# A change to a kernel

A Trainium2 kernel in raw Bass. Each change is traced through the code before it is run; then its result is given, and at the end why.

## The inputs

From the reference program:

~~~python
D_MODEL = 1024
BATCH = 1
SEQ = 1024
DEPTH = 1
HEAD_DIM = 64
GRID_W = 64
N_MEM = 256
NA_HEADS = 6
NA_WIN_ROWS = 8
NA_WIN_COLS = 16
ML_HEADS = 4
ML_CHUNK = 64
GDN_HEADS = 6
GDN_CHUNK = 64
CONV_K = 5
N_DIR = 2
XA_HEADS = 4
XA_HEAD_DIM = D_MODEL // XA_HEADS
D_FF = 4 * D_MODEL
NA_WIDTH = NA_HEADS * HEAD_DIM
ML_WIDTH = ML_HEADS * HEAD_DIM
GDN_WIDTH = GDN_HEADS * HEAD_DIM
D_MIX = NA_WIDTH + ML_WIDTH + GDN_WIDTH
EPS = 1e-6
IN_SIZES = (NA_WIDTH, NA_WIDTH, NA_WIDTH,
            ML_WIDTH, ML_WIDTH, ML_WIDTH, ML_WIDTH, N_DIR * ML_HEADS, N_DIR * ML_HEADS,
            GDN_WIDTH, GDN_WIDTH, GDN_WIDTH, GDN_WIDTH, N_DIR * GDN_HEADS, N_DIR * GDN_HEADS)
IN_OFFSETS = tuple(int(o) for o in np.cumsum(IN_SIZES)[:-1])
P_IN = int(sum(IN_SIZES))
CHUNK = 64
Q_BLOCK = 128
PLE_DIM = 256
FOX_HEADS = 8
FOX_HEAD_DIM = 64
FOX_WIDTH = FOX_HEADS * FOX_HEAD_DIM
RWKV_HEADS = 8
RWKV_HEAD_DIM = 64
RWKV_WIDTH = RWKV_HEADS * RWKV_HEAD_DIM
DECAY_LORA = 64
def setup_inputs(seed=0):
    out = dict(first_inputs(seed))
    for name, value in second_inputs(seed + 1).items():
        if name != "x":
            out[name + "_2"] = value
    return out
def setup_inputs(seed=0):
    import zlib
    import numpy as np
    out = dict(_drawn_inputs(seed))
    spreads = {}
    factors = {'na_rel_bias': 6.281,
     'ml_i_bias': 5.462,
     'norm_xa_w': 4.864,
     'norm_mem_w': 3.556,
     'k_k_2': 2.744,
     'gn_g_2': 4.445,
     'gn_b_2': 23.249,
     'g_ple_2': 200.0,
     'g_ffn_2': 3.393,
     'conv_b_2': 3.298,
     'p_2': 8.0,
     'w_ple_gate_2': 8.0,
     'w_ple_up_2': 8.0}
    for name, (base, spread) in spreads.items():
        noise = np.random.default_rng([zlib.crc32(name.encode()), seed]).standard_normal(out[name].shape)
        drawn = base * np.exp(spread * noise) if base else spread * noise
        out[name] = jnp.asarray(drawn.astype(out[name].dtype))
    for name, factor in factors.items():
        out[name] = (out[name] * factor).astype(out[name].dtype)
    return out
~~~

## The kernel

This version passes the check below. Parts that the changes do not touch are left out, as marked.

~~~python
import math
from contextlib import ExitStack
import numpy as np
import concourse.bass as bass
from concourse import mybir
F32 = mybir.dt.float32
F32R = mybir.dt.float32r
ALU = mybir.AluOpType
ACT = mybir.ActivationFunctionType
AX = mybir.AxisListType
T = 1024
LEVELS = [2, 4, 8, 16, 32]
def constants():
# ... lines 14 to 16 left out
    out, at, col = [], {}, 0
# ... lines 18 to 21 left out
        at[name] = (col, a.shape[1])
# ... lines 23 to 39 left out
    c0 = np.clip(c - 8, 0, 48)
    win = (np.arange(64)[None, :] >= c0[:, None]) & (np.arange(64)[None, :] < c0[:, None] + 16)
# ... lines 42 to 55 left out
def param_columns():
    at, col = {}, 0
    for n, w in PARAM_NAMES + [("gq", 1), ("gk", 1), ("gates", 5), ("gdn_a", 12), ("gdn_dt", 12)]:
        at[n] = col
        col += w
    return at, col
def weight_order():
    def cols(name, c0, n, r0=0, nk=8, w=256):
# ... lines 64 to 72 stand in the diff
    for g in range(17):
        if g < 16:
            yield from cols("w_ff1", 256 * g, 256)
        if g:
            yield from cols("w_ff2", 0, 1024, r0=256 * (g - 1), nk=2, w=1024)
    for c0, n in ((0, 1024), (1024, 512), (1536, 128), (1544, 1792), (3336, 2048)):
        yield from cols("w_in_2", c0, n)
# ... lines 80 to 82 left out
    yield from cols("w_out_2", 0, 1024)
    for g in range(12):
        if g < 11:
            yield from cols("w_up_2", 256 * g, 256)
            yield from cols("w_up_2", 2816 + 256 * g, 256)
        if g:
            yield from cols("w_down_2", 0, 1024, r0=256 * (g - 1), nk=2, w=1024)
# ... lines 90 to 95 left out
    def up(self):
        self.n += 1
        return self.sem, self.step
    def at(self, i):
        return self.sem, (self.base + i + 1) * self.step
    def last(self):
        return self.sem, self.n * self.step
class Banks:
# ... lines 104 to 106 left out
    def take(self, key, ring):
        at = self.spot.get(ring, 0)
        self.spot[ring] = at + 1
        b = ring[at % len(ring)]
        assert key not in self.of, key
        self.of[key] = (b, self.turn[b])
        self.turn[b] += 1
        return self.ps[:, b, :]
    def __getitem__(self, key):
        return self.ps[:, self.of[key][0], :]
    def pair(self, key):
        b = self.of[key][0]
        return self.ps[:, b:b + 2, :]
    def room(self, key):
        b, n = self.of[key]
        return self.free[b], n
    def fill(self, key):
        return self.full[self.of[key][0]], 1
    def filled(self, key):
        b, n = self.of[key]
        return self.full[b], n + 1
    def empty(self, key):
        return self.free[self.of[key][0]], 1
# ... lines 130 to 132 left out
class Tile:
    def __init__(self, key, j, nk, b, m, half, f, hf, a, first, last):
        self.key, self.seg, self.j, self.nk, self.b, self.m = key, key[0], j, nk, b, m
        self.half, self.f, self.hf, self.a, self.first, self.last = half, f, hf, a, first, last
# ... lines 137 to 165 left out
def program(nc, D, out, S):
    cat = constants()[1]
    pat, pn = param_columns()
    pe, ve, ac, po, sp = nc.tensor, nc.vector, nc.scalar, nc.gpsimd, nc.sync
    with ExitStack() as ctx:
# ... lines 171 to 174 left out
        def sig(name, step=1):
            n, of = over[step].pop() if over[step] else (0, sem(name))
            sigs.append(Sig(of, step))
            sigs[-1].n = sigs[-1].base = sigs[-1].covered = n
            return sigs[-1]
        def dma_sig(name):
            return sig(name, 16)
# ... lines 182 to 192 left out
        WR = [place(f"wraw{i}", 4152 + 2048 * i, 2048) for i in range(2)]
        WH = [place(f"whi{i}", 8248 + 2048 * i, 2048, F32R) for i in range(2)]
        WL = [place(f"wlo{i}", 12344 + 2048 * i, 2048, F32R) for i in range(2)]
# ... lines 196 to 209 left out
        def hp(k, n=8):
            return HH[:, k * T:(k + 1) * T], HH[:, (n + k) * T:(n + k + 1) * T]
# ... lines 212 to 220 left out
        def PC(name, k=0, p0=0, p1=128):
            return PB[p0:p1, pat[name] + k:pat[name] + k + 1]
# ... lines 223 to 231 left out
        bk = Banks(PS, [sem(f"bank_filled{b}") for b in range(8)], [sem(f"bank_emptied{b}") for b in range(8)])
        RING, SUM0, SUM1 = (0, 1, 2, 3, 4, 5), (6,), (7,)
        s_wld = [sem(f"weights_loaded{i}") for i in range(2)]
        s_whi, s_wlo = sem("weights_high_part"), sem("weights_low_part")
        vo, ao, go = sig("vector_own_step"), sig("scalar_own_step"), sig("pool_own_step")
# ... lines 237 to 239 left out
        sq, ss, sa = sig("squared"), sig("squares_summed"), sig("squares_added")
        rln, rst = sig("root_log"), sig("root_done")
        rn, rhi, rlo, rlop = sig("normed"), sig("normed_high"), sig("normed_low_vector"), sig("normed_low_pool")
        lhi, llo = sig("part_high"), sig("part_low")
        lp = [dma_sig(f"part_in{i}") for i in range(4)]
        def next_phase():
            for s in sigs:
                if s.step == 16 and s.covered < s.n:
                    sp.wait_ge(*s.last())
                    s.covered = s.n
            nc.all_engine_barrier()
            for s in sigs:
                s.base = s.n
            bk.of.clear()
        order = list(weight_order())
# ... lines 255 to 260 stand in the diff
            w_at[0] += 1
            return j
        def wview(t, j):
            nk, n = order[j][2], order[j][4]
            return t[j % 2][:, 0:nk * n].rearrange("p (k c) -> p k c", k=nk)
        def sp_load(e, upto):
            while loaded[0] < min(upto, len(order)):
                j = loaded[0]
                loaded[0] += 1
# ... lines 270 to 283 stand in the diff
        def ve_cut(e, upto):
            while cut_v[0] < min(upto, len(order)):
                j = cut_v[0]
                cut_v[0] += 1
                m = order[j][2] * order[j][4]
                e.wait_ge(s_whi, j + 1)
                e.tensor_tensor(WL[j % 2][:, 0:m], WR[j % 2][:, 0:m], WH[j % 2][:, 0:m].bitcast(F32),
                                ALU.subtract).then_inc(s_wlo, 1)
        def fm(seg, name, c0, cols, nk=8, r0=0, tok=T, wmax=256, mcols=None):
            half, tiles = min(512, tok), []
            for a in range(0, cols, wmax):
                n = min(wmax, cols - a)
                j = wtile(name, r0, nk, c0 + a, n)
                bs = range(0, mcols or n, 128)
                for b in bs:
                    for hf in range(tok // half):
                        f = (a + b) // 128
                        tiles.append(Tile((seg, f, hf), j, nk, b, min(128, n - b), half, f, hf, a,
                                          b == 0 and hf == 0, b == bs[-1] and hf == tok // half - 1))
            return tiles
        def tm(seg, name, c0, cols, rows, nk=8, wmax=256):
            tiles = []
            for a in range(0, cols, wmax):
                n = min(wmax, cols - a)
                j = wtile(name, 0, nk, c0 + a, n)
                for i in range(rows):
                    tiles.append(Tile((seg, i, a), j, nk, 0, n, n, i, 0, a, i == 0, i == rows - 1))
            return tiles
        def pe_fm(e, t, x, ready=None, ring=None):
            ps = bk.take(t.key, ring or RING)
            wh, wl = wview(WH, t.j), wview(WL, t.j)
            sl, c = slice(t.hf * t.half, (t.hf + 1) * t.half), slice(t.b, t.b + t.m)
            o = ps[0:t.m, 0:t.half]
            if t.first:
                e.wait_ge(s_wlo, t.j + 1)
            e.wait_ge(*bk.room(t.key))
            for k in range(t.nk):
                if ready:
                    e.wait_ge(*ready(k))
                xh, xl = x(k)
                e.matmul(o, wh[:, k, c], xh[:, sl], start=(k == 0), stop=False)
                e.matmul(o, wl[:, k, c], xh[:, sl], start=False, stop=False)
                m = e.matmul(o, wh[:, k, c], xl[:, sl], start=False, stop=(k == t.nk - 1))
            m.then_inc(*bk.fill(t.key))
            if t.last:
                wend[t.j] = bk.filled(t.key)
        def pe_tm(e, t, x, ready=None, ring=None):
            ps = bk.take(t.key, ring or RING)
            wh, wl = wview(WH, t.j), wview(WL, t.j)
            r, o = slice(t.f * 128, (t.f + 1) * 128), ps[:, 0:t.m]
            if t.first:
                e.wait_ge(s_wlo, t.j + 1)
            e.wait_ge(*bk.room(t.key))
            for k in range(t.nk):
                if ready:
                    e.wait_ge(*ready(k))
                xh, xl = x(k)
# ... lines 341 to 355 left out
        def ac_square(e, q, buf, src, s0, nbuf):
            if q >= nbuf:
                e.wait_ge(*ss.at(s0 + q - nbuf))
            e.activation(buf, src, ACT.Square).then_inc(*sq.up())
# ... lines 360 to 389 left out
        def low_done(k):
            return rlop.at(PK.index(k)) if k in PK else rlo.at(VK.index(k))
        def ve_norm_steps(e, gain, rstd, bufs, r0=1):
            for k in range(9):
                if k < 8:
                    b = bufs[k % len(bufs)]
                    if k == 0:
                        e.wait_ge(*rst.at(r0))
# ... lines 398 to 400 left out
                if k - 1 in VK:
                    e.wait_ge(*rhi.at(k - 1))
                    e.tensor_tensor(hp(k - 1)[1], bufs[(k - 1) % len(bufs)], hp(k - 1)[0].bitcast(F32), ALU.subtract).then_inc(*rlo.up())
                yield
        def ve_norm(e, gain, rstd, bufs, r0=1):
            for _ in ve_norm_steps(e, gain, rstd, bufs, r0):
                pass
        def ac_high_of(e, k, bufs, n0=0):
            e.wait_ge(*rn.at(n0 + k))
            e.activation(hp(k)[0], bufs[k % len(bufs)], ACT.Copy).then_inc(*rhi.up())
# ... lines 411 to 413 left out
        def po_low(e, bufs):
            for k in PK:
                e.wait_ge(*rhi.at(k))
                e.tensor_tensor(hp(k)[1], bufs[k % len(bufs)], hp(k)[0].bitcast(F32), ALU.subtract).then_inc(*rlop.up())
# ... lines 418 to 429 left out
        def a1():
# ... lines 431 to 434 left out
            acc = [AF[:, 4 * T + 3084 + j * T:4 * T + 3084 + (j + 1) * T] for j in range(2)]
            sgb = [AF[:, 6 * T + 3084 + j * T:6 * T + 3084 + (j + 1) * T] for j in range(2)]
            RING3, MLR = (0, 1, 2), (3, 4, 5, 6, 7)
            def mk(k):
                return AF[:, 7 * T + 256 * k:7 * T + 256 * (k + 1)]
            def mp(k):
# ... lines 441 to 456 stand in the diff
                return R(off, 2048, 0, 4).rearrange("p (d t) -> p d t", d=2)
            def col(q):
                return R(colT + 64 * q, 64).rearrange("p (d c h) -> p d c h", d=2, c=8)
            rI, rF, rS, rM = rows(OT), rows(qT), rows(TMP), rows(RM)
            aC, mC, smC = (col(q) for q in range(3))
            Mend, Mprev, fC, gC, wC = (col(q) for q in range(3, 8))
# ... lines 463 to 472 left out
            def stage(t):
                if t in memory:
                    n = memory.index(t) % 4
                    return ACC[n // 2][:, 256 * (n % 2):256 * (n % 2) + 256]
                return AF[:, 512 * (no[t.key] % 4):512 * (no[t.key] % 4 + 1)]
            def out_sig(t):
                return xkv_out[memory.index(t) % 4] if t in memory else s_o[no[t.key] % 4]
            def room(t):
                n = memory.index(t) if t in memory else no[t.key]
                return out_sig(t).at(n // 4 - 1)
            def goes(t):
                ps = bk[t.key]
                if t.seg == "ml_v":
                    return va(t.f)[:, :, 0:64], ps[:, 0:256].rearrange("p (h d) -> p h d", h=4)
                if t.seg == "ml_kt":
                    return R(kTM + t.f * 256, 256), ps[:, 0:256]
                if t.seg in kept:
                    off = {"ml_q": qT, "ml_k": kT, "ml_o": oG}[t.seg]
                    return R(off + t.f * T + t.hf * 512, 512), ps
                if t.seg in by_rows:
                    return stage(t)[:, 0:t.m], ps[:, 0:t.m]
                return stage(t)[0:t.m, 0:t.half], ps[0:t.m, 0:t.half]
            def evacuation_waits(e, t):
                e.wait_ge(*bk.filled(t.key))
                if t.seg == "ml_v":
                    e.wait_ge(*ml_ones.at(0))
                elif t.seg == "ml_q":
# ... lines 500 to 512 stand in the diff
                elif t.key in by_vector:
                    evacuation_waits(e, t)
                    e.tensor_copy(*goes(t)).then_inc(*bk.empty(t.key))
# ... lines 516 to 521 stand in the diff
                    e.activation(b, bk[t.key], ACT.Sigmoid).then_inc(*zsig.up())
                elif t.key not in by_vector:
                    evacuation_waits(e, t)
                    o, i = goes(t)
                    f = ACT.Sigmoid if t.seg == "ml_o" else ACT.Copy
                    e.activation(o, i, f, scale={"na_q": -0.125, "ml_q": 0.125}.get(t.seg, 1.0)).then_inc(*bk.empty(t.key))
                if t.seg in kept:
                    return
                o = out_sig(t)
# ... lines 531 to 539 stand in the diff
                    e.dma_start(S[t.seg][t.f * 128:t.f * 128 + t.m, t.hf * 512:(t.hf + 1) * 512],
                                b[0:t.m, :]).then_inc(*o.up())
# ... lines 542 to 548 stand in the diff
                yield from rest(4)
                e.wait_ge(*ml_in.at(1))
                for s in cout:
                    e.wait_ge(*s.last())
                e.activation(rS, rF, ACT.Abs).then_inc(*ao.up())
                yield
                e.wait_ge(*ao.last())
# ... lines 556 to 564 left out
            def ve_gates(e):
# ... lines 566 to 568 left out
                for d in range(2):
                    st = slice(None, None, -1) if d else slice(None)
# ... lines 571 to 601 left out
                for g in range(2):
                    s_ = slice(64 * g, 64 * g + 64)
# ... lines 604 to 624 left out
            def at(base, q, g, c):
                return R(base + q * T + c * 128, 128, 64 * g, 64 * g + 64)
            def chunk(d, i):
                return 7 - i if d else i
            def pe_unit(e, d, i):
                c, u = chunk(d, i), (d, i)
                tok = slice(c * 128, (c + 1) * 128)
# ... lines 632 to 772 left out
            def ve_heads(e):
# ... lines 774 to 782 left out
                for f, hf in turned:
# ... lines 784 to 786 left out
                    e.scalar_tensor_tensor(g, bk["ml_y", f, hf], PC("ml_norm_w", f), g, ALU.mult,
# ... lines 788 to 790 left out
            def ac_heads(e):
# ... lines 792 to 798 left out
                e.activation(ssum, ssum, ACT.Ln, bias=EPS, scale=1 / 64).then_inc(*ao.up())
                e.wait_ge(*ao.last())
                e.activation(ssum, ssum, ACT.Exp, scale=-0.5).then_inc(*mh_root.up())
                yield
                yield
                for f in range(2):
                    yield
# ... lines 806 to 811 stand in the diff
                    pe_sum(e, "mem", k, msq[k % 2], 0, 0, 256, 1)
                for n, t in enumerate(memory):
                    (pe_tm if t.seg in by_rows else pe_fm)(e, t, mp, llo.at if n == 0 else None)
                    if 1 <= n <= 4:
                        for q in range(4 * n - 4, 4 * n):
                            pe_sum(e, "rms", q, sqb[q % 4], 7, 8, 512, 2)
                for t in conved:
# ... lines 819 to 825 stand in the diff
                    yield from units(e, pe_unit)
                    yield from pe_heads(e)
                together(tiles(late), beside())
            def ve_a1(e):
                e.wait_ge(*s_const.at(1))
                for k in range(8):
                    if k == 0:
                        e.wait_ge(*rst.at(0))
                    e.scalar_tensor_tensor(mk(k), mk(k), PC("norm_mem_w", k), mrstd, ALU.mult, ALU.mult).then_inc(*rn.up())
                ve_cut(e, 1)
# ... lines 836 to 838 left out
                normed = ve_norm_steps(e, lambda k: PC("norm_mix_w", k), rstd, bufs, 2)
                for n, t in enumerate(memory):
# ... lines 841 to 845 left out
                for t in conved:
                    if t.first:
                        ve_cut(e, t.j + 2)
                    if t.hf == 1:
                        a, x, g = acc[t.f % 2], raw[t.f % 3], sgb[t.f % 2]
                        e.wait_ge(*bk.emptied((t.seg, t.f, 0)))
                        e.wait_ge(*bk.emptied(t.key))
                        e.tensor_scalar(a, x[:, 0:T], PC("gdn_conv_w", t.f), None, ALU.mult).then_inc(*vo.up())
                        for tap in range(1, 5):
                            e.wait_ge(*vo.last())
                            m = e.scalar_tensor_tensor(a, x[:, tap:tap + T], PC("gdn_conv_w", 9 * tap + t.f), a,
# ... lines 857 to 860 left out
                def tiles(part):
                    for t in part:
                        ve_evacuate(e, t)
                        yield
                together(tiles(early), ve_gates(e))
# ... lines 866 to 868 left out
                together(tiles(late), beside())
            def ac_a1(e):
                e.dma_start(AF[:, 7 * T:9 * T].rearrange("p (k t) -> p k t", k=8),
                            D["memT"].rearrange("(k p) t -> p k t", p=128)).then_inc(*s_mem.up())
                e.dma_start(CB[:, :], D["consts"]).then_inc(*s_const.up())
                e.dma_start(PB[:, :], D["params"]).then_inc(*s_const.up())
                xt = D["xT"].rearrange("(k p) t -> p k t", p=128)
# ... lines 876 to 882 left out
                ac_cut(e, 1)
# ... lines 884 to 886 left out
                for n, t in enumerate(memory):
# ... lines 888 to 892 left out
                    elif n == 4:
                        ac_root(e, "rms", rstd, 512, 2)
                    elif n < 13:
                        ac_high_of(e, n - 5, bufs, 8)
                for t in conved:
                    if t.first:
                        ac_cut(e, t.j + 2)
# ... lines 900 to 906 left out
                    if t.hf == 1:
# ... lines 908 to 912 left out
                        e.dma_start(S["gd_qkv"][t.f * 128:(t.f + 1) * 128, :], g).then_inc(*cout[t.f % 2].up())
                def tiles(part):
                    for t in part:
                        ac_evacuate(e, t)
                        yield
                together(tiles(early), ac_gates(e))
# ... lines 919 to 921 left out
                together(tiles(late), beside())
            def po_a1(e):
# ... lines 924 to 926 left out
                e.wait_ge(*bk.filled(memory[-1].key))
# ... lines 928 to 932 left out
            def sp_a1(e):
                sp_load(e, late[-1].j + 3)
            pe_a1(pe), ve_a1(ve), ac_a1(ac), po_a1(po), sp_a1(sp)
        projected = len(sigs)
        cacc, csig, csil, cpad = sig("conv_done"), sig("conv_sigmoid"), sig("conv_silu"), sig("conv_padded")
        zsig, cout, xkv_out = sig("z_sigmoid"), [dma_sig(f"conv_out{i}") for i in range(2)], [dma_sig(f"xkv_out{i}") for i in range(4)]
        ml_in, ml_ones, ml_log, ml_rows = dma_sig("ml_in"), sig("ml_ones"), sig("ml_log"), sig("ml_rows")
# ... lines 940 to 946 stand in the diff
        RING8 = (0, 1, 2, 3, 4, 5, 6, 7)
        HELD = (6, 7)
        def head_norm(tag, OT, nf, heads, TMPo, dst, gain, gate, turn, half):
            w = heads * 64
            sqr, ssum = R(TMPo, 8 * w), R(TMPo + 8 * w, 8 * heads)
            ov = v6(R(OT, 8 * w))
# ... lines 953 to 990 left out
        def pe_na(e):
            qT, kT, BI, PX, TB = (nab[n] for n in ("q", "k", "BI", "PX", "TB"))
            for p in range(3):
# ... lines 994 to 1002 left out
                for r in range(18):
                    u = 16 * p + r
                    if r < 16:
                        key, r0 = ("na_s", p, r), na_window(r)
# ... lines 1007 to 1028 left out
                    if r >= 2:
                        r2 = r - 2
                        key, r0 = ("na_y", p, r2 // 8), na_window(r2)
# ... lines 1032 to 1034 left out
                        if r2 == 0:
                            e.wait_ge(*na_v.at(2 * p + 1))
# ... lines 1037 to 1107 left out
        def sp_na(e):
            qT, kT, vT, vS, PX, YO = (nab[n] for n in ("q", "k", "v", "vs", "PX", "YO"))
            rel = D["rel"].tensor
            for p in range(3):
# ... lines 1112 to 1116 left out
                e.dma_start(R(qT, T), S["na_q"][p * 128:(p + 1) * 128, :]).then_inc(*na_q.up())
                e.dma_start(R(kT, T), S["na_k"][p * 128:(p + 1) * 128, :]).then_inc(*na_k.up())
                if p:
                    e.wait_ge(*bk.filled(("na_y", p - 1, 1)))
                for off, t0, n in ((vT, 0, 8), (vS, 64, 7)):
                    e.dma_start(R(off, 128 * n).rearrange("p (i c) -> p i c", i=n),
                                S["na_v"][t0:t0 + 128 * n, p * 128:(p + 1) * 128].rearrange("(i p) c -> p i c", p=128)).then_inc(*na_v.up())
                for h in range(2):
                    e.wait_ge(*bk.emptied(("na_y", p, h)))
                    e.dma_start(S["y"][p * 128:(p + 1) * 128, h * 512:(h + 1) * 512], R(YO, 512)).then_inc(*na_out.up())
        def gdn():
# ... lines 1128 to 1134 left out
            def ac_in(e):
                e.dma_start(R(QKV, 9 * T).rearrange("p (k t) -> p k t", k=9),
                            S["gd_qkv"].rearrange("(k p) t -> p k t", p=128)).then_inc(*gd_in.up())
                e.dma_start(R(X0, T, 0, 24), S["gd_g"]).then_inc(*gd_in.up())
# ... lines 1139 to 1159 left out
            def ve_gates(e):
# ... lines 1161 to 1180 left out
                for b in range(2):
                    src = g96[EGL + b].rearrange("p (i d q g) -> p i d q g", i=8, d=2, g=2)
                    for g in range(2):
                        p = slice(64 * g, 64 * g + 64)
                        e.tensor_copy(ESJ[p, b::2, 0, :], src[p, :, 0, :, g]).then_inc(*vo.up())
                        e.tensor_copy(ESJ[p, 1 - b::2, 1, :], src[p, ::-1, 1, :, g]).then_inc(*vo.up())
# ... lines 1187 to 1231 left out
            def ve_unit_rows(e):
                for f in range(6):
                    src = R(QKV + f * T, T)
                    e.wait_ge(*un_root.at(f))
                    e.tensor_tensor(src, src, un_rt[f % 2], ALU.mult).then_inc(*un_done.up())
# ... lines 1237 to 1289 left out
            def pe_prep(e, n):
# ... lines 1291 to 1305 left out
                for at, f in ((0, 0), (192, 3)):
                    for q in range(3):
                        for c in range(2):
                            for g in range(2):
                                def tok(f):
# ... lines 1311 to 1344 left out
            def ve_prep(e, n):
# ... lines 1346 to 1352 left out
                pair = bk.pair(("gd_kk", n))
                e.wait_ge(*bk.filled(("gd_kk", n)))
                e.wait_ge(*gd_mask[d].at(s))
                e.tensor_tensor(halves(M), pair[:, :, 0:192], halves(M), ALU.mult).then_inc(*vo.up())
                at = halves(R(ats[d][s % 2], 384))
                m_done = vo.last()
                e.tensor_tensor(at, pair[:, :, 192:384], at, ALU.mult).then_inc(*bk.empty(("gd_kk", n)))
# ... lines 1360 to 1381 left out
            def ac_prep(e, n):
# ... lines 1383 to 1390 left out
                first = ao.last()
                e.activation(D2, Ym, ACT.Relu, scale=-1.0).then_inc(*ao.up())
                e.wait_ge(*first)
# ... lines 1394 to 1405 left out
                e.activation(halves(R(wks[d][s % 2], 384)), bk.pair(("gd_w", n))[:, :, 0:192], ACT.Copy).then_inc(*bk.empty(("gd_w", n)))
                yield
            def po_prep(e, n):
# ... lines 1409 to 1413 left out
                first = go.last()
                e.tensor_tensor(D2, D2, m6("V64" if d else "U64"), ALU.mult).then_inc(*go.up())
                e.wait_ge(*first)
# ... lines 1417 to 1430 left out
            def pe_scan(e, s):
                for k in (2 * s, 2 * s + 1):
# ... lines 1433 to 1453 left out
                    U = R(Us[s % 2][b], 384)
# ... lines 1455 to 1475 left out
            def ve_scan(e, s):
                for k in (2 * s, 2 * s + 1):
                    b = k % 2
                    U, pair = halves(R(Us[s % 2][b], 384)), bk.pair(("gd_a", k))
# ... lines 1480 to 1483 left out
                    e.tensor_tensor(U, U, pair[:, :, 0:192], ALU.subtract).then_inc(*gd_sub.up())
# ... lines 1485 to 1491 left out
                    e.tensor_tensor(ST_, FADE_, bk.pair(("gd_k", k))[:, :, 0:192], ALU.add).then_inc(*bk.empty(("gd_k", k)))
# ... lines 1493 to 1536 left out
            ac.dma_start(R(Z, 3 * T).rearrange("p (k t) -> p k t", k=3),
                         S["gd_z"].rearrange("(k p) t -> p k t", p=128)).then_inc(*gd_in.up())
# ... lines 1539 to 1552 left out
        na_q, na_k, na_v, na_rel, na_out = (dma_sig(f"na_{n}") for n in ("q_in", "k_in", "v_in", "rel_in", "out"))
# ... lines 1554 to 1567 left out
        def a2():
# ... lines 1569 to 1583 left out
            def ac_out(e):
                ac_parts(e, S["y"], 8, hp, bufs)
                e.dma_start(xv, D["xT"].rearrange("(k p) t -> p k t", p=128)).then_inc(*x_back.up())
                e.dma_start(KM.rearrange("p (k t) -> p k t", k=8),
                            S["xk"].rearrange("(k p) t -> p k t", p=128)).then_inc(*kv_in.up())
                e.dma_start(VM.rearrange("p (k t) -> p k t", k=2),
                            S["xv"].rearrange("(k p) t -> p k t", p=128)).then_inc(*kv_in.up())
# ... lines 1591 to 1711 left out
            def ac_half(e, h, hf):
                yield from in_turn(ac_scores(e, h, hf, s) for s in range(2))
                for dv in range(2):
# ... lines 1715 to 1721 left out
                    e.dma_start(S["xo"][row:row + 128, hf * 512:(hf + 1) * 512], xob).then_inc(*xo_out.up())
# ... lines 1723 to 1751 left out
        def a3():
            bufs, rstd = [AF2[:, j * T:(j + 1) * T] for j in range(2)], AF2[:, 2 * T:3 * T]
            stage = [AF2[:, 512 * j:512 * (j + 1)] for j in range(4)]
# ... lines 1755 to 1782 left out
            def ve_a3(e):
# ... lines 1784 to 1799 left out
                for k in range(8):
                    if k == 0:
                        e.wait_ge(*rst.at(1))
                    e.scalar_tensor_tensor(xk(k), xk(k), PC("norm_out_w", k), rstd2, ALU.mult, ALU.mult).then_inc(*out_mul.up())
# ... lines 1804 to 1836 left out
        def a4():
# ... lines 1838 to 1841 left out
            first = fm("fox_qk", "w_in_2", 0, 1024) + tm("fox_v", "w_in_2", 1024, 512, 8) + fm("fox_f", "w_in_2", 1536, 128)
            shift, gates = fm("shift", "w_in_2", 1544, 1792), fm("gates", "w_in_2", 3336, 2048)
            lora = [(j, hf, g) for j in range(4) for hf in range(2) for g in range(2)]
            no = {t.key: i for i, t in enumerate(first)}
            no.update({("lora",) + u: len(first) + i for i, u in enumerate(lora)})
            no.update({t.key: len(first) + 16 + i for i, t in enumerate(gates)})
            def stage(key):
                return AF[:, 512 * (no[key] % 8):512 * (no[key] % 8 + 1)]
            def room(key):
                return s_o[no[key] % 8].at(no[key] // 8 - 1)
# ... lines 1852 to 1866 left out
            def ve_a4(e):
                ve_norm(e, lambda k: PC("g_mix_2", k), rstd, bufs, -1)
                e.wait_ge(*rlop.at(1))
                for t in first:
                    if t.first:
                        ve_cut(e, t.j + 2)
                    if no[t.key] % 2:
# ... lines 1874 to 1876 left out
                        e.tensor_copy(stage(t.key)[:, 0:n], bk[t.key][:, 0:n]).then_inc(*bk.empty(t.key))
                for t in shift:
# ... lines 1879 to 1893 left out
                    e.scalar_tensor_tensor(d, d, PC("mu_shift_2", t.f), raw[:, 1:T + 1], ALU.mult, ALU.add).then_inc(*sh_dif.up())
# ... lines 1895 to 1902 left out
            def ac_a4(e):
                e.dma_start(S["x_spill"].rearrange("(k p) t -> p k t", p=128), xv).then_inc(*x_spilled.up())
# ... lines 1905 to 1907 left out
                for t in first:
# ... lines 1909 to 1918 left out
                    if t.seg == "fox_v":
                        e.dma_start(S["fox_v"][t.f * 128:(t.f + 1) * 128, t.a:t.a + n], b).then_inc(*o.up())
# ... lines 1921 to 1924 left out
                for t in shift:
# ... lines 1926 to 1943 left out
                    e.dma_start(S["zr"][t.f * 128:(t.f + 1) * 128, :], d).then_inc(*dif_out[0 if t.f == 13 else t.f % 2].up())
                scaled = 0
                for u in lora:
# ... lines 1947 to 1950 left out
                    e.activation(stage(key), bk[key], ACT.Sigmoid, bias=PC(("w0_2", "a0_2")[g], j)).then_inc(*bk.empty(key))
# ... lines 1952 to 1957 left out
                    e.dma_start(S["rw_d"][row:row + 128, hf * 512:(hf + 1) * 512], stage(key)).then_inc(*s_o[no[key] % 8].up())
                for t in gates:
# ... lines 1960 to 1963 left out
                    e.activation(stage(t.key), bk[t.key], ACT.Sigmoid).then_inc(*bk.empty(t.key))
                    e.wait_ge(*bk.emptied(t.key))
                    e.dma_start(S["gates"][t.f * 128:(t.f + 1) * 128, t.hf * 512:(t.hf + 1) * 512],
                                stage(t.key)).then_inc(*s_o[no[t.key] % 8].up())
# ... lines 1968 to 1971 left out
            def sp_a4(e):
                e.dma_start(WU[0:64, :], D["w_decay_up_2"]).then_inc(*lora_in.up())
                e.dma_start(WU[64:128, :], D["w_aaa_up_2"]).then_inc(*lora_in.up())
# ... lines 1975 to 1993 left out
        def b2():
            cr, r1, r2 = (R(X0 + j * T, T, 0, 8) for j in range(3))
            at_ = [H0]
            def room(n):
                at_[0] += n
                assert at_[0] <= F0 + 12160
                return at_[0] - n
# ... lines 2001 to 2008 left out
            ac.dma_start(r1, S["fox_f"]).then_inc(*fx_f.up())
            ve.wait_ge(*fx_f.at(0))
            ve.tensor_scalar(r1, r1, PC("gates", 4, 0, 8), None, ALU.add).then_inc(*fx_bias.up())
# ... lines 2012 to 2022 left out
            sp.wait_ge(*fx_sum.at(0))
            sp.dma_start(S["fox_c"], cr).then_inc(*fx_c.up())
# ... lines 2025 to 2041 left out
            def chunks(qb):
                nk = (qb + 1) * 128
                return [(a, min(512, nk - a)) for a in range(0, nk, 512)]
            def by_vector(g, a):
# ... lines 2046 to 2119 left out
            def ac_block(e, p, qb):
                nk = (qb + 1) * 128
# ... lines 2122 to 2183 left out
            def ve_fox(e):
                for p in range(4):
                    yield from rest(FX_REST)
                    for w, (base, _, _) in enumerate(SIDES):
# ... lines 2188 to 2190 left out
                        src, rs = R(base, T), lgs[(22 * p + 2 * w + 1) % 4]
                        e.wait_ge(*fx_root.at(2 * p + w))
                        e.scalar_tensor_tensor(src, src, PC("gk") if w else neg_gain, rs, ALU.mult, ALU.mult).then_inc(*fx_normed.up())
# ... lines 2194 to 2250 left out
            def sp_fox(e):
                for p in range(4):
# ... lines 2253 to 2257 left out
                    e.dma_start(R(VF, T).rearrange("p (i c) -> p i c", i=8),
                                S["fox_v"][:, p * 128:(p + 1) * 128].rearrange("(i p) c -> p i c", p=128)).then_inc(*fx_v.up())
                    for g in range(2):
                        e.dma_start(R(NCB[g], T), S["fox_c"][2 * p + g:2 * p + g + 1, :].to_broadcast([128, T])).then_inc(*fx_nc.up())
                    yield from rest(FX_REST + 8)
                    for qh in range(2):
# ... lines 2264 to 2267 left out
                        e.dma_start(S["y2"][p * 128:(p + 1) * 128, qh * 512:(qh + 1) * 512], yo).then_inc(*fx_out.up())
# ... lines 2269 to 2277 left out
            ve.tensor_scalar(neg_gain, PC("gq"), -1.0, None, ALU.mult).then_inc(*vo.up())
            sp.dma_start(R(WG, 512), D["w_gate_up_2"]).then_inc(*rw_wg.up())
# ... lines 2280 to 2290 left out
            def landed(i):
# ... lines 2292 to 2326 left out
            def sp_load_unit(e, i):
# ... lines 2328 to 2330 left out
                tok, s = slice(i * 128, (i + 1) * 128), ins[i % 2]
                e.dma_start(R(s, 1536).rearrange("p (f t) -> p f t", f=12),
                            S["zr"][0:1536, tok].rearrange("(f p) t -> p f t", p=128)).then_inc(*rw_in[i % 2].up())
                e.dma_start(R(s + 1536, 1024).rearrange("p (f t) -> p f t", f=8),
                            S["rw_d"][:, tok].rearrange("(f p) t -> p f t", p=128)).then_inc(*rw_in[i % 2].up())
                if i >= 4:
                    e.wait_ge(*bk.filled(("rw_gate", i - 4)))
                e.dma_start(dgs[i % 4], S["zr"][1664:1792, tok]).then_inc(*rw_dg[i % 4].up())
# ... lines 2339 to 2342 left out
            def pe_pre(e, i):
# ... lines 2344 to 2354 left out
                for n, (src, _) in enumerate(turns(i)):
                    ps = bk.take(("rw_turn", i, n), ONE_BANK)
                    e.wait_ge(*(rw_al.at(i), landed(i), rw_kn.at(i), rw_bn.at(i))[n])
# ... lines 2358 to 2363 left out
            def ve_pre(e, i):
                Rt, Kt, Vt, lw, th_a = parts_of(i)
                yield from rest(RW_REST)
                e.wait_ge(*landed(i))
# ... lines 2368 to 2448 left out
            def po_pre(e, i):
                Rt, Kt, Vt, lw, th_a = parts_of(i)
                yield from rest(RW_REST)
                e.wait_ge(*landed(i))
# ... lines 2453 to 2541 left out
            def ve_in(e, i):
                pair = bk.pair(("rw_mb", i))
# ... lines 2544 to 2546 left out
                e.tensor_tensor(gq(R(M, 512)), split(pair, 0), m24("Vs"), ALU.mult).then_inc(*vo.up())
                m_done = vo.last()
                e.tensor_tensor(gq(R(Ba, 512)), split(pair, 256), m24("Us"), ALU.mult).then_inc(*bk.empty(("rw_mb", i)))
# ... lines 2550 to 2552 left out
                pair = bk.pair(("rw_qb", i))
# ... lines 2554 to 2556 left out
                e.tensor_tensor(gq(R(qbs[i % 2], 512)), split(pair, 0), m24("U64"), ALU.mult).then_inc(*vo.up())
                e.tensor_tensor(gq(R(Br, 512)), split(pair, 256), m24("U64"), ALU.mult).then_inc(*bk.empty(("rw_qb", i)))
# ... lines 2559 to 2663 left out
            def ve_scan(e, i):
                O, y = R(Os[i % 2], 512), ys[i % 2]
                for b in range(2):
                    h = (64 * b, 64 * b + 64)
                    u, o, pair = R(us[i % 2], 512, *h), R(Os[i % 2], 512, *h), bk.pair(("rw_a", i, b))[h[0]:h[1]]
# ... lines 2669 to 2672 left out
                    e.tensor_tensor(gq(u), gq(u), split(pair, 0), ALU.add).then_inc(*rw_sub.up())
                    e.tensor_tensor(qg(o), qg(o), split(pair, 256), ALU.add).then_inc(*bk.empty(("rw_a", i, b)))
# ... lines 2675 to 2764 left out
        def a5():
# ... lines 2766 to 2769 left out
            for f in range(0, 8, 2):
                js = [wtile(n, 0, 4, f * 128, 256) for n in ("w_o_fox_2", "w_o_rwkv_2")]
# ... lines 2772 to 2781 left out
            def ve_a5(e):
# ... lines 2783 to 2791 left out
                for k in range(8):
                    e.wait_ge(*lhi.at(8 + k))
                    e.tensor_tensor(hp(k)[1], xk(k), hp(k)[0].bitcast(F32), ALU.subtract).then_inc(*llo.up())
# ... lines 2795 to 2806 left out
            def ac_a5(e):
# ... lines 2808 to 2812 left out
                for k in range(8):
                    e.wait_ge(*merged.at(2 * k + 1))
                    e.activation(hp(k)[0], xk(k), ACT.Copy).then_inc(*lhi.up())
                e.wait_ge(*llo.at(15))
                e.dma_start(xv, S["x_spill"].rearrange("(k p) t -> p k t", p=128)).then_inc(*x_back.up())
# ... lines 2818 to 2821 left out
            def sp_a5(e):
                for n, t in enumerate(tiles):
# ... lines 2824 to 2829 left out
                    e.dma_start(gbs[n % 6], S["gates"][row:row + 128, t.hf * 512:(t.hf + 1) * 512]).then_inc(*g_in[n % 6].up())
# ... lines 2831 to 2835 left out
        def a6():
# ... lines 2837 to 2842 left out
            for g in range(12):
                if g < 11:
                    js = [wtile("w_up_2", 0, 8, 2816 * s + 256 * g, 256) for s in range(2)]
# ... lines 2846 to 2867 left out
            def ve_a6(e):
                ve_norm(e, lambda k: PC("g_ffn_2", k), rstd, bufs, -1)
                e.wait_ge(*rlop.at(1))
                for part, g in turns():
# ... lines 2872 to 2877 left out
                    for n, t in enumerate(up[g]):
# ... lines 2879 to 2890 left out
                        e.scalar_tensor_tensor(acc, raw[:, 1:513], PC("conv_w_2", 44 + j), acc, ALU.mult, ALU.add).then_inc(*vo.up())
                        e.wait_ge(*vo.last())
                        e.scalar_tensor_tensor(acc, raw[:, 0:512], PC("conv_w_2", j), acc, ALU.mult, ALU.add).then_inc(*cv_done.up())
# ... lines 2894 to 2934 left out
            pe_a6(pe), ve_a6(ve), ac_a6(ac), po_low(po, bufs), po_added_squares(po, sqb), sp_load(sp, down[-1][-1].j + 3)
        a6()
        next_phase()
        ple_done, x_out = sig("ple_added"), dma_sig("x_out")
        def a7():
# ... lines 2940 to 2944 left out
            for f in range(0, 8, 2):
                js = [wtile("w_ple_gate_2", 0, 8, f * 128, 256), wtile("w_ple_up_2", 0, 2, f * 128, 256)]
                for s, j in enumerate(js):
                    for ff in range(2):
                        for hf in range(2):
                            tiles.append(Tile(("ple", s, f + ff, hf), j, (8, 2)[s], ff * 128, 128, 512, f + ff, hf, s,
                                              ff + hf == 0, ff + hf == 2))
            def pe_a7(e):
                e.wait_ge(*llo.at(1))
                for n, t in enumerate(tiles):
                    pe_fm(e, t, pp if t.a else hp, low_done if n == 0 else None)
            def ve_a7(e):
                ve_parts(e, 2, pp, bufs)
                e.wait_ge(*llo.at(1))
                ve_norm(e, lambda k: PC("g_ple_2", k), rstd, bufs, -1)
                for n, t in enumerate(tiles):
                    if t.first:
                        ve_cut(e, t.j + 2)
# ... lines 2963 to 2969 left out
            def ac_a7(e):
                ac_parts(e, D["pT"], 2, pp, bufs)
# ... lines 2972 to 2974 left out
                for n, t in enumerate(tiles):
                    if t.first:
                        ac_cut(e, t.j + 2)
# ... lines 2978 to 2982 left out
                    elif t.hf:
                        e.wait_ge(*ple_done.at(2 * t.f + t.hf))
                        e.dma_start(out[t.f * 128:(t.f + 1) * 128, :], xk(t.f)).then_inc(*x_out.up())
            pe_a7(pe), ve_a7(ve), ac_a7(ac), po_low(po, bufs), sp_load(sp, len(order))
        a7()
        for s in sigs:
# ... lines 2989 to 2995 stand in the diff
           ("y", [1024, T]), ("xo", [1024, T]), ("x_spill", [1024, T]), ("fox_qk", [1024, T]), ("fox_v", [T, 512]),
           ("fox_f", [8, T]), ("fox_c", [8, T]), ("zr", [1792, T]), ("rw_d", [1024, T]), ("gates", [2048, T]), ("y2", [1024, T])]
DIRECT = ["w_in", "w_out", "w_xq", "w_xkv", "w_xo", "w_ff1", "w_ff2", "w_in_2", "w_decay_up_2", "w_aaa_up_2",
          "w_gate_up_2", "w_o_fox_2", "w_o_rwkv_2", "w_out_2", "w_up_2", "w_down_2", "w_ple_gate_2", "w_ple_up_2"]
def layout(z):
    def turned(a):
# ... lines 3002 to 3009 left out
    at, n = param_columns()
# ... lines 3011 to 3013 left out
    for name, key in (("gq", "g_qnorm_2"), ("gk", "g_knorm_2")):
        p[:, at[name]] = np.concatenate([z[key][0], z[key][0]])
    g = at["gates"]
# ... lines 3017 to 3037 left out
~~~

## The check

Each version is built for the chip and then run in the instruction-level simulator with its race detector on. The run must end, and the outputs must be finite and agree with the reference within bounds. A version can fail by a data race, a semaphore race, a deadlock, NaN or inf, wrong values, a read of memory that it has not written, or a refusal by the build. The simulator fills memory that was never written with NaN and refuses most reads of bytes that still belong to an earlier tile.

## Change 1, to the kernel above

~~~diff
--- before.py
+++ after.py
@@ -64,9 +64,13 @@
         for a in range(0, n, w):
             yield name, r0, nk, c0 + a, min(w, n - a)
     yield from cols("w_xkv", 0, 2048)
-    for c0, n in ((2192, 1152), (2176, 140), (3728, 24), (1408, 256), (1664, 256), (1152, 256), (1408, 256),
-                  (0, 384), (384, 384), (1920, 256), (768, 384), (3344, 384)):
+    yield from cols("w_in", 2192, 1152)
+    yield "w_in", 0, 8, (2176, 3728), 56
+    for c0, n in ((1408, 256), (1664, 256), (1152, 256), (1408, 256), (0, 384), (384, 384), (1920, 256)):
         yield from cols("w_in", c0, n)
+    yield "w_in", 0, 4, 768, 384
+    yield "w_in", 512, 4, 768, 384
+    yield from cols("w_in", 3344, 384)
     yield from cols("w_out", 0, 1024)
     yield from cols("w_xq", 0, 1024)
     yield from cols("w_xo", 0, 1024)
@@ -255,6 +259,7 @@
         wend = {}
         w_at = [0]
         loaded, cut_a, cut_v = [0], [0], [0]
+        landed = [0, 0]
         def wtile(name, r0, nk, c0, n):
             j = w_at[0]
             assert order[j] == (name, r0, nk, c0, n), (order[j], name, r0, nk, c0, n)
@@ -270,14 +275,17 @@
                 name, r0, nk, c0, n = order[j]
                 if j >= 2:
                     e.wait_ge(s_wlo, j - 1)
-                src = D[name][r0:r0 + 128 * nk, c0:c0 + n].rearrange("(k p) c -> p k c", p=128)
-                e.dma_start(wview(WR, j), src).then_inc(s_wld[j % 2], 16)
+                parts = ((c0[0], 0, 32), (c0[1], 32, n - 32)) if isinstance(c0, tuple) else ((c0, 0, n),)
+                for c, to, m in parts:
+                    src = D[name][r0:r0 + 128 * nk, c:c + m].rearrange("(k p) c -> p k c", p=128)
+                    e.dma_start(wview(WR, j)[:, :, to:to + m], src).then_inc(s_wld[j % 2], 16)
+                landed[j % 2] += 16 * len(parts)
         def ac_cut(e, upto):
             while cut_a[0] < min(upto, len(order)):
                 j = cut_a[0]
                 cut_a[0] += 1
                 m = order[j][2] * order[j][4]
-                e.wait_ge(s_wld[j % 2], 16 * (j // 2 + 1))
+                e.wait_ge(s_wld[j % 2], 16 * sum(2 if isinstance(o[3], tuple) else 1 for o in order[j % 2:j + 1:2]))
                 if j >= 2:
                     e.wait_ge(*wend[j - 2])
                 e.activation(WH[j % 2][:, 0:m], WR[j % 2][:, 0:m], ACT.Copy).then_inc(s_whi, 1)
@@ -441,16 +449,20 @@
                 return MH[:, 2048 + k * 256:2048 + (k + 1) * 256], MH[:, k * 256:(k + 1) * 256]
             memory = fm("xk", "w_xkv", 0, 1024, tok=256) + tm("xv", "w_xkv", 1024, 1024, 2)
             conved = fm("gd_qkv", "w_in", 2192, 1152)
-            early = fm("ml_if", "w_in", 2176, 140, mcols=128) + fm("gd_g", "w_in", 3728, 24) + tm("ml_kt", "w_in", 1408, 256, 8)
+            j = wtile("w_in", 0, 8, (2176, 3728), 56)
+            early = [Tile(("gates", 0, hf), j, 8, 0, 56, 512, 0, hf, 0, hf == 0, hf == 1) for hf in range(2)]
+            early += tm("ml_kt", "w_in", 1408, 256, 8)
             early += tm("ml_v", "w_in", 1664, 256, 8) + fm("ml_q", "w_in", 1152, 256) + fm("ml_k", "w_in", 1408, 256)
             late = fm("na_q", "w_in", 0, 384) + fm("na_k", "w_in", 384, 384) + fm("ml_o", "w_in", 1920, 256)
-            late += tm("na_v", "w_in", 768, 384, 8) + fm("gd_z", "w_in", 3344, 384)
+            js = [wtile("w_in", 512 * b, 4, 768, 384) for b in range(2)]
+            late += [Tile(("na_v", i, 0), js[0], 8, 0, 384, 384, i, 0, 0, i == 0, i == 7) for i in range(8)]
+            late += fm("gd_z", "w_in", 3344, 384)
             by_rows = ("na_v", "ml_kt", "ml_v", "xv")
             kept = ("ml_kt", "ml_v", "ml_q", "ml_k", "ml_o")
             staged = [t for t in early + late if t.seg not in kept]
             no = {t.key: i for i, t in enumerate(staged)}
             by_vector = {t.key for i, t in enumerate(memory + early + late) if i % 2 and t.seg not in ("na_q", "ml_q", "ml_o")}
-            by_vector |= {t.key for t in staged if t.seg in ("ml_if", "gd_z")}
+            by_vector |= {t.key for t in staged if t.seg in ("gates", "gd_z")}
             kTM, qT, kT, RM, oG = X0, X0 + 2 * T, X0 + 4 * T, X0 + 6 * T, F0 + 2 * T
             vA, OT, colT, TMP = F0 + 4 * T, F0 + 4 * T + 2080, F0 + 4 * T + 4128, F0 + 4 * T + 4932
             def rows(off):
@@ -500,13 +512,17 @@
                     e.wait_ge(*ml_rows.at(0))
                 elif t.seg not in kept:
                     e.wait_ge(*room(t))
+                    if t not in memory and no[t.key] in (4, 5):
+                        e.wait_ge(*gd_g_out.at(no[t.key] - 4))
             def ve_evacuate(e, t):
                 if t.first:
                     ve_cut(e, t.j + 2)
-                if t.seg == "ml_if":
+                if t.seg == "na_v" and t.last:
+                    ve_cut(e, t.j + 3)
+                if t.seg == "gates":
                     evacuation_waits(e, t)
-                    e.tensor_scalar(stage(t)[0:16, :], bk[t.key][0:16, :], PC("gates", 0, 0, 16), None,
-                                    ALU.add).then_inc(*bk.empty(t.key))
+                    e.tensor_scalar(stage(t)[0:16, :], bk[t.key][0:16, :], PC("gates", 0, 0, 16), None, ALU.add).then_inc(*vo.up())
+                    e.tensor_copy(stage(t)[32:56, :], bk[t.key][32:56, :]).then_inc(*bk.empty(t.key))
                 elif t.seg == "gd_z":
                     e.wait_ge(*zsig.at(no[t.key] - no["gd_z", 0, 0]))
                     e.tensor_tensor(stage(t), bk[t.key], stage(t), ALU.mult).then_inc(*bk.empty(t.key))
@@ -516,6 +532,8 @@
             def ac_evacuate(e, t):
                 if t.first:
                     ac_cut(e, t.j + 2)
+                if t.seg == "na_v" and t.last:
+                    ac_cut(e, t.j + 3)
                 b = None if t.seg in kept else stage(t)
                 if t.seg == "gd_z":
                     evacuation_waits(e, t)
@@ -531,9 +549,10 @@
                 e.wait_ge(*bk.emptied(t.key))
                 if t.seg in by_rows:
                     e.dma_start(S[t.seg][t.f * 128:(t.f + 1) * 128, t.a:t.a + t.m], b[:, 0:t.m]).then_inc(*o.up())
-                elif t.seg == "ml_if":
-                    rows_ = S["ml_if"].rearrange("a d h t -> (a d h) t")
-                    e.dma_start(rows_[:, t.hf * 512:(t.hf + 1) * 512], b[0:16, :]).then_inc(*o.up())
+                elif t.seg == "gates":
+                    rows_, tok = S["ml_if"].rearrange("a d h t -> (a d h) t"), slice(t.hf * 512, (t.hf + 1) * 512)
+                    e.dma_start(rows_[:, tok], b[0:16, :]).then_inc(*o.up())
+                    e.dma_start(S["gd_g"][:, tok], b[32:56, :]).then_inc(*gd_g_out.up())
                 elif t.seg == "xk":
                     e.dma_start(S["xk"][t.f * 128:(t.f + 1) * 128, :], b[:, 0:256]).then_inc(*o.up())
                 else:
@@ -542,7 +561,7 @@
             def ac_gates(e):
                 yield from rest(5)
                 for hf in range(2):
-                    n = no["ml_if", 0, hf]
+                    n = no["gates", 0, hf]
                     e.wait_ge(*s_o[n % 4].at(n // 4))
                 for j, r in enumerate((rI, rF)):
                     e.dma_start(r, S["ml_if"][j].rearrange("d h t -> h d t")).then_inc(*ml_in.up())
@@ -806,6 +825,30 @@
                     for hf in range(2):
                         e.wait_ge(*bk.emptied(("ml_y", f, hf)))
                     e.dma_start(S["y"][384 + f * 128:512 + f * 128, :], R(oG + f * T, T)).then_inc(*mh_out.up())
+            def pe_na_v(e, pair):
+                for t in pair:
+                    bk.take(t.key, RING3)
+                for b in range(2):
+                    j = pair[0].j + b
+                    wh, wl = wview(WH, j), wview(WL, j)
+                    if pair[0].first:
+                        e.wait_ge(s_wlo, j + 1)
+                    for t in pair:
+                        if b == 0:
+                            e.wait_ge(*bk.room(t.key))
+                        r, o = slice(t.f * 128, (t.f + 1) * 128), bk[t.key][:, 0:384]
+                        for k in range(4):
+                            xh, xl = hp(4 * b + k)
+                            e.matmul(o, xh[:, r], wh[:, k, :], start=(b + k == 0), stop=False)
+                            e.matmul(o, xl[:, r], wh[:, k, :], start=False, stop=False)
+                            m = e.matmul(o, xh[:, r], wl[:, k, :], start=False, stop=(b == 1 and k == 3))
+                        if b:
+                            m.then_inc(*bk.fill(t.key))
+                        elif t.last:
+                            m.then_inc(*nv_half.up())
+                            wend[j] = nv_half.at(0)
+                if pair[1].last:
+                    wend[pair[0].j + 1] = bk.filled(pair[1].key)
             def pe_a1(e):
                 e.wait_ge(*s_const.at(1))
                 for k in range(8):
@@ -819,7 +862,10 @@
                     pe_fm(e, t, hp, low_done if t is conved[0] else None)
                 def tiles(part):
                     for t in part:
-                        (pe_tm if t.seg in by_rows else pe_fm)(e, t, hp, None, RING3)
+                        if t.seg != "na_v":
+                            (pe_tm if t.seg in by_rows else pe_fm)(e, t, hp, None, RING3)
+                        elif t.f % 2 == 0:
+                            pe_na_v(e, part[part.index(t):][:2])
                         yield
                 together(tiles(early), pe_gates(e))
                 def beside():
@@ -940,7 +986,7 @@
         ml_exps, ml_coef, mlo = sig("ml_exponents"), sig("ml_coefficients"), sig("ml_output")
         mlx, mlm, mlw, mlab = ([sig(f"ml_{n}{d}") for d in range(2)] for n in ("exp", "masked", "weighted_v", "abs"))
         mh_sq, mh_sum, mh_root, mh_done = (sig(f"ml_heads_{n}") for n in ("squared", "summed", "root", "normed"))
-        mh_out = dma_sig("ml_heads_out")
+        mh_out, gd_g_out, nv_half = dma_sig("ml_heads_out"), dma_sig("gd_g_out"), sig("na_v_first_half")
         a1()
         next_phase()
         stage_over(projected)
@@ -2989,7 +3035,7 @@
             if s.step == 16 and s.covered < s.n:
                 sp.wait_ge(*s.last())
         for i in range(2):
-            sp.wait_ge(s_wld[i], 16 * ((loaded[0] + 1 - i) // 2))
+            sp.wait_ge(s_wld[i], landed[i])
 SCRATCH = [("na_q", [384, T]), ("na_k", [384, T]), ("na_v", [T, 384]), ("ml_q", [256, T]), ("ml_k", [256, T]),
            ("ml_kt", [T, 256]), ("ml_v", [T, 256]), ("ml_o", [256, T]), ("ml_if", [2, 2, 4, T]),
            ("gd_qkv", [1152, T]), ("gd_z", [384, T]), ("gd_g", [24, T]), ("xk", [1024, 256]), ("xv", [256, 1024]),
~~~

### Trace

1. Hunks in order.
- `weight_order`: the `ml_if` and `gd_g` entries merge into one entry `(2176, 3728), 56`; `na_v` becomes two entries, `nk=4`, 384 wide, `r0` 0 and 512.
- `landed = [0, 0]`: new counter in `program`.
- `sp_load`: two DMAs into `WR` for a tuple entry, both on `s_wld[j % 2]`; adds to `landed`.
- `ac_cut`: the wait on `s_wld` counts tuple entries twice.
- Tile lists: two "gates" tiles (`m=56`), eight `na_v` tiles (`m=384`); `no` shifts.
- `evacuation_waits`: wait on `gd_g_out` for `no` 4 and 5.
- `ve_evacuate`, `ac_evacuate`: extra cut at the last `na_v` tile; gates evacuation in two instructions; two gates stores.
- `ac_gates`: key renamed.
- `pe_na_v`: banks of `RING3`, `WH`/`WL`, `nv_half`, `wend`.
- New signals `gd_g_out`, `nv_half`; the final wait uses `landed[i]`.

2. Weight numbering. `w_xkv` is j=0..7, `gd_qkv` 8..12, gates 13, `ml_kt` 14, `ml_v` 15, `ml_q` 16, `ml_k` 17, `na_q` 18-19, `na_k` 20-21, `ml_o` 22, `na_v` 23-24, `gd_z` 25-26. The `wtile` calls come in this order, so the assert holds. Sizes are 8×56 = 448 and 4×384 = 1536, both within the 2048 of a slot.

3. Gates load. `parts` is `(2176, 0, 32)` and `(3728, 32, 24)`, so all 56 columns of the view are written. `IN_SIZES` puts the mLSTM gates at 2176..2191 and the GDN gates at 3728..3751, the end of `P_IN` = 3752. For j=13, `order[1:14:2]` has 7 entries with one tuple, so the wait is 128, which covers both DMAs. For j=15 it is 144. Can a later load fill the count? Load 15 waits for `s_wlo` ≥ 14, which follows cut 13, so it cannot.

4. Gates tiles. `pe_fm` writes `ps[0:56, 0:512]`. VectorE reads partitions 0:16 and 32:56; each instruction has one PSUM tensor input, and its input and output start on the same partition. The stage writes are disjoint. `bk.empty` now rides on the `tensor_copy` only, while the store of `b[0:16, :]` needs the `tensor_scalar`. The Trainium skill, "PSUM — Partial Sum Buffer", states the VectorE queue is strict FIFO, which does not state completion order. The unchanged `ve_prep` has this shape (`vo.up()` then `bk.empty`), which is support only. This remains a possible race.

5. Stage slots. Gates hold `no` 0 and 1, `na_q` 2..7, `na_k` 8..13, `na_v` 14..21, `gd_z` 22..27. Slots 0 and 1 are reused at `no` 4 and 5. `room` covers the `ml_if` store, and `gd_g_out.at(0)` = 16 and `.at(1)` = 32 cover the `gd_g` stores. Is 16 ambiguous with two DMAs in flight? The Trainium skill, "DMA: Bandwidth & Descriptors", warns that two DMAs in flight on one semaphore can fill each other's count. No printed wait separates store hf=0 from store hf=1, so the wait for 16 at `no` 4 could be met by a mix of both. By then ScalarE has passed `s_o` waits, none of which name `gd_g_out`. A semaphore race is possible here. `na_q` is evacuated by ScalarE, which issued both stores earlier, so the values exist.

6. `pe_na_v` banks. A pair takes two of the three banks, for example b0,b1, then b2,b0. `room` for b0 in the second pair needs the evacuation of tile 0, which was filled in the first pair's b=1 pass, so no cycle forms. `start=(b + k == 0)` is set on the first of the three matmuls only. The two open groups sit in different banks, so neither clears the other's written bits. `hp(4*b + k)` matches rows `512*b + 128*k`. The output is 384 ≤ 512 columns.

7. Cuts. At `na_v` first, `ac_cut(25)` cuts up to j=24, waiting on `wend[22]` (the last `ml_o` fill), which is earlier on TensorE. TensorE waits `s_wlo` 24 and 25, given by `ve_cut(25)` at the same tile before its `filled` wait. At tile 7, `ac_cut(26)` cuts j=25 and waits `wend[23] = nv_half.at(0)`. TensorE raises this in the last pair's b=0 pass, which needs the room left by tile 4, evacuated before tile 7 on both engines. `gd_z` first cuts j=26 against `wend[24]`, the fill of tile 7. `WH[1]` is overwritten after its last read, since matmuls complete in program order. `pe_a1` is traced first, so the `wend` keys exist. This closes.

8. The new name. `landed = [0, 0]` is bound in `program`, read in `sp_load` and in the last loop. The listing has `def landed(i):` at about line 2291. Does it rebind the same name? It is printed with 12 spaces of indent. Names of `program`'s scope stand at 8 spaces (`def wtile`, `def b2():`, `def a5():`). At 12 spaces it belongs to a nested phase function (`b2`, or one defined in the left-out lines), like `def sp_load_unit` beside it. A `def` there makes a local of that function and leaves `program`'s list alone. `sp_load` resolves `landed` lexically to `program`'s list, even when called from that phase, and uses `landed[j % 2] +=`, which is item assignment and needs no `nonlocal`. The RWKV `landed(i)` calls see the local function. No collision arises.

9. Final wait. `landed[i]` equals the total increments on `s_wld[i]`, including the extra 16 on the odd semaphore. `gd_g_out` is a `dma_sig`, so `next_phase` waits for its last value, 32, before `gdn` reads `S["gd_g"]`. `na_v` stores write `S["na_v"][rows, 0:384]` from a 512-wide slot, so the whole tensor is written.

10. Back to step 5. The `gd_g` store has 24 partitions; the largest k ≤ 16 dividing 24 is 12, so the sequencer posts 4 at once for each DMA. After both issues the semaphore holds 8 before any data lands, and any 8 engine completions out of 24 reach 16. Between the stores and the wait, ScalarE runs the `ml_kt`, `ml_v`, `ml_q`, `ml_k` tiles, so in time both have long landed, but no wait orders their two increments on `gd_g_out`. Store hf=1 is issued after `bk.emptied` of the second gates tile and after `room` waits with negative index, none of which name `gd_g_out`. The passing version put the two `gd_g` stores on different `s_o` slots. Lines 563-571 of the old `ac_gates` concern `ao` steps and are partly left out.

11. Weighing. Numbering, banks, cuts and the `landed` name close. The `gd_g_out.at(0)` wait is structurally ambiguous on every schedule: 16 of a 32-count shared by two unordered DMAs, guarding the overwrite of stage slot 0. The split gates evacuation is a lesser, possible data race. The forecast is a semaphore race at `no` 4, with a data-race report on slot 0 as the next likeliest form.

Verdict before the run: it fails with a semaphore race (chance of passing: 22 in 100).

### Result

The version failed with a semaphore race.

~~~text
SemaphoreRace: Activation (I-4182) waits for semaphore $183 gd_g_out >= 16, which can be met by Activation (I-4095) (incremented it to 16) and also by Activation (I-4098) (incremented it to 32): on hardware the wait may pass after either.
~~~

## Trying a fix

Steps 5 and 10 of the trace found it: I-4095 and I-4098 are the two "gates" stores into `S["gd_g"]`, and nothing orders them. I-4182 waits for `gd_g_out.at(0)`, 16, while the pair raises $183 to 32. Only the full count names both stores.

~~~diff
--- before.py
+++ after.py
@@ -514,5 +514,5 @@
                     e.wait_ge(*room(t))
                     if t not in memory and no[t.key] in (4, 5):
-                        e.wait_ge(*gd_g_out.at(no[t.key] - 4))
+                        e.wait_ge(*gd_g_out.at(1))
             def ve_evacuate(e, t):
                 if t.first:
~~~

The wait becomes 32, the sum of both increments, so neither store can be missing when slots 0 and 1 are written again. Both stores are issued by ScalarE before its `na_q` tiles, so no cycle forms and no semaphore is added. The split gates evacuation, whose first write is signalled only on `vo`, may still race; `ve_prep` passes with the same shape on its PSUM reads. The two-pass `na_v` is the other risk. Chance of passing: 77 in 100.

The patched version passed the check.

The patched version passes, which bears out the cause of the race; it was not run on a chip. Waiting for 32 cures the fault, and the program really waits for both stores. It adds more order than needed: at `no` 4 only the store from slot 0 matters, yet the wait now also covers the one from slot 1, which gives up that overlap. `no` 5 already waited for 32.

## Why change 1 failed

A wait that counts DMAs in flight is safe from an increment it did not count only if that increment is ordered after the wait or after the increments counted. The store of half 1 is neither here. Before the change the `gd_g` stores were ordinary staged tiles, each guarded by the `s_o` semaphore of its slot; `room` now covers only `b[0:16, :]`.

A chip carries the same ambiguity: the old wait by itself does not prove that half 0 was fully read.

The trace in hindsight. Steps 5 and 10 decided it. One sentence of step 10 is false: it says lines 563-571 of the old `ac_gates` concern `ao` steps, but `ac_gates` ends by line 564, line 565 is `def ve_gates`, and the printed `ao` steps stand at lines 553 and 555. One sentence of step 7 is partly false: it has `ve_cut(25)` at the first `na_v` tile give both `s_wlo` 24 and 25. Count 24 comes earlier, from `ve_cut(24)` at the first `ml_o` tile (j=22), and only 25 comes from `ve_cut(25)`. Neither slip affected the forecast.

Step 4's doubt about the split gates evacuation is settled for the checker only: the patched version keeps those two instructions unchanged and passes, which says nothing about the chip. The pass also supports the cut and bank ordering of steps 6 and 7 and the scoping of `landed`.

Step 8 inferred the enclosing function from indentation across left-out lines. Step 10's "in time both have long landed" was a guess.

To carry over. When a change adds a DMA semaphore that guards the reuse of several buffers, count the DMAs that can be in flight on it at each wait. A wait for less than their total is safe only if each increment it does not count is ordered after the wait or after the increments it counts. Where that order is missing, use one semaphore per buffer or wait for the total.
